# A change to a kernel

A Trainium2 kernel in Tile. Each change is traced through the code before it is run; then its result is given, and at the end why.

## The inputs

From the reference program:

~~~python
D_MODEL = 1024
BATCH = 1
SEQ = 1024
DEPTH = 2
GRID_W = 64
CTX_LEN = 256
N_EVEN = (DEPTH + 1) // 2
N_ODD = DEPTH // 2
EPS = 1e-6
ROPE_BASE = 10000.0
F32 = jnp.float32
S5_WIDTH = D_MODEL // 2
S5_GROUP = 16
S5_GROUPS = S5_WIDTH // S5_GROUP
S5_STATE = 64
MLA_HEADS = 8
MLA_NOPE = 64
MLA_ROPE = 32
MLA_V = 64
MLA_Q_RANK = D_MODEL // 4
MLA_KV_RANK = D_MODEL // 8
ATT_BLOCK = 128
EVEN_SIZES = (S5_WIDTH, MLA_Q_RANK, MLA_KV_RANK, MLA_ROPE)
EVEN_IN = sum(EVEN_SIZES)
EVEN_MIX = S5_WIDTH + MLA_HEADS * MLA_V
RET_HEADS = 4
RET_DK = 128
RET_DV = 128
RET_CHUNK = 128
RET_QK = RET_HEADS * RET_DK
RET_VW = RET_HEADS * RET_DV
RET_DECAY_OFFSETS = (0.0, 0.5)
HG_HEADS = 4
HG_DK = 128
HG_DV = 128
HG_CHUNK = 64
HG_QK = HG_HEADS * HG_DK
HG_VW = HG_HEADS * HG_DV
ODD_SIZES = (RET_QK, RET_QK, RET_VW, RET_VW, HG_QK, HG_QK, HG_QK, HG_VW, HG_VW)
ODD_IN = sum(ODD_SIZES)
ODD_MIX = RET_VW + HG_VW
D_FF = -(-8 * D_MODEL // (3 * 256)) * 256
~~~

The reference program's inputs, by name, type and shape:

~~~text
x: float32 [1, 1024, 1024]
c: float32 [1, 1024]
ctx: float32 [1, 256, 1024]
c_ctx: float32 [1024]
w_mod: float32 [2, 1024, 6144]
b_mod: float32 [2, 6144]
norm1_g: float32 [2, 1024]
norm2_g: float32 [2, 1024]
ffn_w1: float32 [2, 1024, 2816]
ffn_w3: float32 [2, 1024, 2816]
ffn_w2: float32 [2, 2816, 1024]
w_in_even: float32 [1, 1024, 928]
w_out_even: float32 [1, 1024, 1024]
s5_a_re: float32 [1, 2, 32, 64]
s5_a_im: float32 [1, 2, 32, 64]
s5_log_dt: float32 [1, 2, 32]
s5_b_re: float32 [1, 2, 32, 64, 16]
s5_b_im: float32 [1, 2, 32, 64, 16]
s5_c_re: float32 [1, 2, 32, 16, 64]
s5_c_im: float32 [1, 2, 32, 16, 64]
s5_d: float32 [1, 512]
s5_w_glu: float32 [1, 512, 512]
mla_q_norm: float32 [1, 256]
mla_w_uq: float32 [1, 256, 768]
mla_kv_norm: float32 [1, 128]
mla_w_ukv: float32 [1, 128, 1024]
w_in_odd: float32 [1, 1024, 4608]
w_out_odd: float32 [1, 1024, 1024]
ret_gn: float32 [1, 512]
hg_lb_logits: float32 [2, 512]
hg_gn: float32 [1, 512]
final_norm: float32 [1024]
~~~

## The kernel

This version passes the check below. Parts that the changes do not touch are left out, as marked.

~~~python
import itertools
import math
import types
import concourse.bass as bass
import concourse.tile as tile
from concourse import mybir
F32 = mybir.dt.float32
F32R = mybir.dt.float32r
I32 = mybir.dt.int32
AF = mybir.ActivationFunctionType
ALU = mybir.AluOpType
AX = mybir.AxisListType
PSUM = bass.MemoryType.PSUM
DRAM = bass.MemoryType.DRAM
P = 128
D = 1024
KT = D // P
CTX = 256
LAT = 1024
T = CTX + LAT
# ... lines 21 to 25 left out
SEGS = ((0, 256, 1), (256, 512, 0), (768, 512, 0))
HALF = (640, 512)
HSEGS = (((0, 384, 0), (384, 256, 0)), ((0, 384, 0), (384, 256, 1)))
QSEGS = ((0, 0, 384, 256), (0, 384, 256, 640), (1, 0, 384, 896), (1, 384, 256, 0))
NCH = T // 8
def build(tc, a):
    nc = tc.nc
    V, S, G, PE, Q = nc.vector, nc.scalar, nc.gpsimd, nc.tensor, nc.sync
    SC = 96.0 ** -0.5
    def tt(e, out, in0, in1, op):
        return e.tensor_tensor(out=out, in0=in0, in1=in1, op=op)
    def stt(out, in0, scalar, in1, op0, op1):
        return V.scalar_tensor_tensor(out=out, in0=in0, scalar=scalar, in1=in1, op0=op0, op1=op1)
    con = tc.alloc_tile_pool(name="con", bufs=1)
    big = tc.alloc_tile_pool(name="big", bufs=1)
    xpool = [None]
    def xa_tile(shape, dt, name):
        if xpool[0] is not None:
            xpool[0].release()
        xpool[0] = tc.alloc_tile_pool(name="xa_" + name, bufs=1, side="right", reuse_waits="tile")
        return xpool[0].tile(shape, dt, name=name)
    dram = tc.alloc_tile_pool(name="dram", bufs=1, space=DRAM)
    ident = con.tile([P, P], F32, name="ident")
    Q.dma_start(out=ident, in_=a["ident"])
    cols = con.tile([P, 64], F32, name="cols")
    Q.dma_start(out=cols, in_=a["cols"])
# ... lines 52 to 60 left out
    Q.dma_start(out=bmod, in_=a["bmod"])
    mod = con.tile([P, 2, 6, 2, KT], F32, name="mod")
# ... lines 63 to 68 left out
    Q.dma_start(out=cin, in_=a["cin"])
    cst = con.tile([P, KT, 32], F32, name="cst")
    V.memset(cst, 0.0)
    S.activation(out=cst[:, :, 0:2], in_=cin, func=AF.Silu)
# ... lines 73 to 76 left out
    S.activation(out=lb[:, 1:3], in_=lb[:, 1:3], func=AF.Exp)
    tt(V, lb[:, 2], lb[:, 1], lb[:, 2], ALU.add)
    V.reciprocal(out=lb[:, 2], in_=lb[:, 2])
    tt(V, lb[:, 0], lb[:, 1], lb[:, 2], ALU.mult)
    V.tensor_scalar(out=lb[:, 1], in0=lb[:, 0], scalar1=-1.0, scalar2=1.0, op0=ALU.mult, op1=ALU.add)
    def mod_done(l, part, ps, pp):
        sb = con.tile([P, 256], F32, name="modsb", tag="msb")
        S.copy(out=sb, in_=ps)
# ... lines 85 to 95 left out
        ps = []
# ... lines 97 to 132 left out
    def rsqrt(out, src, n, scale=1.0):
        v = con.tile([P, 8], F32, name="rsv", tag="rsv", bufs=2)[:, :n]
        V.tensor_scalar(out=v, in0=src, scalar1=scale, scalar2=EPS, op0=ALU.mult, op1=ALU.add)
        tt(G, out, v, nhalf[:, :n], ALU.pow)
    def rstd_col(acc, n, width, pp, tag="aux", bufs=1):
# ... lines 138 to 144 left out
    def rstd_bc(rs, n, pp, tag="aux", bufs=1):
        pr = pp.tile([P, 512], F32, name="prow", tag=tag, bufs=bufs)
# ... lines 147 to 151 left out
    def split(e_hi, hi, lo, src):
        if e_hi is S:
            S.copy(out=hi, in_=src)
        else:
            e_hi.tensor_copy(out=hi, in_=src)
        tt(V, lo, src, hi.bitcast(F32), ALU.subtract)
    def norm_parts(x, pr, l, ps_, pa, hi, lo, wp, seg, tag="sq", bufs=3, width=512):
        t0, n, m = seg
# ... lines 160 to 178 left out
    def norm_apply(x, pr, l, ps_, pa, hi, lo, wp, seg, tag="sq", bufs=2, width=512):
# ... lines 180 to 187 left out
        PE.matmul(ps, wh, xh, start=start, stop=False)
        PE.matmul(ps, wh, xl, start=False, stop=False)
        PE.matmul(ps, wl, xh, start=False, stop=stop)
# ... lines 191 to 193 left out
        return V.tensor_scalar(out=out, in0=in0, scalar1=s1, scalar2=s2, op0=op0, op1=op1)
# ... lines 195 to 220 left out
        are, aim = prm[:, 0], prm[:, 1]
        dt, w1, w2, w3, mag = [new() for _ in range(5)]
# ... lines 223 to 252 left out
        V.reciprocal(out=den, in_=den)
# ... lines 254 to 275 left out
        V.tensor_copy(out=L12[:, 1, 1], in_=pwi[:, 8])
# ... lines 277 to 318 left out
        Q.dma_start(out=m_d[:, d, :, g0:g0 + 4].rearrange("p i g j k -> p i (g j k)"), in_=bm)
# ... lines 320 to 345 left out
        Q.dma_start(out=dk, in_=a["s5_mask"])
# ... lines 347 to 362 left out
    sa = tc.alloc_tile_pool(name="s5a", bufs=1, side="right", reuse_waits="tile")
    pp = tc.alloc_tile_pool(name="p1", bufs=1, reuse_waits="tile", space=PSUM)
    wp = tc.alloc_tile_pool(name="w1", bufs=1, reuse_waits="tile")
    prm = sa.tile([P, 3, 32], F32, name="prm")
    Q.dma_start(out=prm, in_=a["s5_a"])
# ... lines 368 to 375 left out
        t0, n, m = seg
        Q.dma_start(out=x[:, :, t0:t0 + n], in_=a["xT"][:, :, t0:t0 + n])
    early = wp.tile([P, 5120], F32, name="early", tag="early")
    ring = itertools.cycle([early[:, D * i:D * i + D] for i in range(4)])
    us = itertools.cycle([early[:, 4096 + 512 * i:4608 + 512 * i] for i in range(2)])
    def wev(src, raws=None):
        wh = wp.tile([P, KT, P], F32R, name="wh", tag="wh", bufs=3)
        wl = wp.tile([P, KT, P], F32R, name="wl", tag="wl", bufs=3)
# ... lines 384 to 386 left out
        for i, raw in enumerate(raws):
# ... lines 388 to 394 left out
    def wev_all(src, raws=None):
# ... lines 396 to 399 left out
        def __init__(self, seg):
            self.seg, self.k = seg, 0
            self.acc = xpool[0].tile([P, 512], F32, name="acc", bufs=2)
# ... lines 403 to 413 left out
        def col(self):
            return rstd_col(self.acc, self.seg[1], 0, pp, "pt")
    def mm_k(ps, w, seg, k):
        t0, n, m = seg
        mm3(ps, w[0][:, k, :], w[1][:, k, :], hh[:, k, t0:t0 + n], hl[:, k, t0:t0 + n], k == 0, k == KT - 1)
    def proj_mm(w, seg):
        ps = pp.tile([P, 512], F32, name="psmm", tag="mm", bufs=3)[:, :seg[1]]
# ... lines 421 to 424 left out
        t0, n, m = seg
        uS = next(us)[:, :n].rearrange("p (s n) -> p s n", s=8)
        S.copy(out=uS.rearrange("p s n -> p n s")[:, :, ::-1], in_=ps.rearrange("p (n s) -> p n s", s=8))
        Q.dma_start(out=u_d[:, i, :, t0 // 8:(t0 + n) // 8].rearrange("s c n -> c s n"), in_=uS)
# ... lines 429 to 431 left out
        for _ in range(n):
# ... lines 433 to 436 left out
        for _ in range(n):
# ... lines 438 to 441 left out
        t0, n, m = seg
# ... lines 443 to 471 left out
        st = [Stats(seg) for seg in SEGS[:2]]
# ... lines 473 to 479 left out
        pr = rstd_bc(rs, CTX, pp)
# ... lines 481 to 495 left out
        Q.dma_start(out=bcb[:, :, 0:512], in_=a["s5_bc"][:, 0:2].rearrange("p f g k -> p f (g k)"))
        Q.dma_start(out=bcc[:, :, 0:512], in_=a["s5_bc"][:, 2:4].rearrange("p f g k -> p f (g k)"))
# ... lines 498 to 509 left out
        pr = rstd_bc(rs, 512, pp)
        fm(2)
        rs, prev = three(w, SEGS[1], pr, prev, st[2].col, lambda k: st[2].step(2 if k == 0 else 1 if k < 7 else 0))
        pr = rstd_bc(rs, 512, pp)
        fm(4)
        _, prev = three(w, SEGS[2], pr, prev, None, lambda k: None)
# ... lines 516 to 522 left out
    sb = tc.alloc_tile_pool(name="s5b", bufs=1, side="right", reuse_waits="tile")
    xpool[0] = None
# ... lines 525 to 529 left out
        for _ in range(n):
# ... lines 531 to 533 left out
    def raw():
        return sb.tile([P, KT, P], F32, name="wraw", tag="raw", bufs=3)
# ... lines 536 to 543 left out
        Q.dma_start(out=ug[16 * s:16 * s + 16], in_=u_d[s].rearrange("t (g k) n -> k (t g) n", k=16))
    Q.dma_start(out=ug_d, in_=ug)
    s5q(2)
    def lat_norm(seg):
        t0, n, m = seg
# ... lines 549 to 561 left out
    ws = [wev_all(a["w_even"][4 + i], [raw()]) for i in range(3)]
# ... lines 563 to 569 left out
    Q.dma_start(out=rope, in_=a["rope_m"])
    wkr = wp.tile([P, KT, 2, 64], F32R, name="wkr", tag="wh", bufs=3)
    rw = raw()[:, :, 0:64]
    Q.dma_start(out=rw, in_=a["w_kr"])
    split(S, wkr[:, :, 0], wkr[:, :, 1], rw)
    for (t0, n, m) in SEGS:
        ps = pp.tile([P, 512], F32, name="psmm", tag="mm", bufs=3)
# ... lines 577 to 583 left out
        S.copy(out=kt2[0:64, :n], in_=ps[64:128, :n])
# ... lines 585 to 590 left out
        S.copy(out=kt2[0:32, :n].bitcast(F32R), in_=kt1[0:32, :n])
        tt(V, kt1[0:32, :n], kt1[0:32, :n], kt2[0:32, :n], ALU.subtract)
        Q.dma_start(out=kr_d[0, :, tsl], in_=kt2[0:32, :n])
        Q.dma_start(out=kr_d[1, :, tsl], in_=kt1[0:32, :n])
# ... lines 595 to 599 left out
    for (src, th, tl) in ((a["w_uk"], ukh, ukl), (a["w_uv"], uvh, uvl)):
        rw = t512("wraw")
        Q.dma_start(out=rw, in_=src.rearrange("p h c -> p (h c)"))
# ... lines 603 to 608 left out
        Q.dma_start(out=ml[:, :gn], in_=min_d[:, d, g0:g0 + gn])
# ... lines 610 to 621 left out
    for j, (t0, n, m) in enumerate(SEGS):
# ... lines 623 to 628 left out
    Q.dma_start(out=wq, in_=a["w_uqr"])
# ... lines 630 to 632 left out
        for (t0, n, m) in SEGS:
# ... lines 634 to 662 left out
    def attention(wp, pp):
# ... lines 664 to 672 left out
        wx = [wp.tile([P, D], F32R, name=f"wx{i}") for i in range(4)]
# ... lines 674 to 687 left out
        def steps(n):
            for _ in range(n):
                i = next(scan, None)
                if i is not None:
                    s5_step(i)
        def w_unit(p):
            raw = wp.tile([P, 2, P], F32, name="wqr", tag="mo", bufs=2)
# ... lines 695 to 704 left out
        def q_unit(p, s):
            t0, n, m = SEGS[s]
            tsl = slice(t0, t0 + n)
            wh, wl = wqs[p % 2][:, 0], wqs[p % 2][:, 1]
# ... lines 709 to 719 left out
        def block(p, s, b):
            B = types.SimpleNamespace(p=p, s=s, b=b, ctx=s == 0, pt=[None] * 4, ph={})
            B.nk = 2 if B.ctx else 10
            B.st = wp.tile([P, 4, 4], F32, name="st", bufs=3)
# ... lines 724 to 739 left out
        def s_exp(B, j, sp):
            pt = wp.tile([P, T], F32, name="pt", bufs=8)
            for i, ps in enumerate(sp):
                if B.ctx:
                    o, st, dd = pt[:, i * CTX:(i + 1) * CTX], B.st[:, i, 3:4], den[:, B.p, i // 2, 8 + i % 2, 0:1]
                    B.pt[i] = o
                else:
                    o, st = pt[:, 512 * i:min(512 * i + 512, T)], B.st[:, j, 3:4]
# ... lines 748 to 774 left out
            of = wp.tile([P, 512], F32, name="of", bufs=2)
# ... lines 776 to 783 left out
        def o_load(*ps):
            if not flat:
                flat.extend(big.tile([P, KT * T], F32R, name=n, tag=t) for n, t in (("mh", "H1"), ("ml", "H0")))
# ... lines 787 to 839 left out
        def r_out(p0, p1):
            n = 20 * (p1 - p0)
            pr = pp.tile([P, 512], F32, name="pr", tag="S", bufs=4)[:, :P]
# ... lines 843 to 847 left out
        def y_load(i):
            ys.append(wp.tile([P, 8, NCH], F32, name="ys", tag="kb", bufs=4))
            Q.dma_start(out=ys[i].rearrange("p t n -> p (t n)"), in_=y_d[i])
        def y_gelu(i):
            yg.append(wp.tile([P, T], F32, name="yg", tag="pt", bufs=8))
            S.activation(out=yg[i].rearrange("p (n t) -> p t n", t=8), in_=ys[i], func=AF.Gelu_apprx_tanh)
        def y_split(i):
            tag, n = (("kb", 4), ("pt", 8))[i // 2]
            yh.append(wp.tile([P, T], F32R, name="yh", tag=tag, bufs=n))
            yl.append(wp.tile([P, T], F32R, name="yl", tag=tag, bufs=n))
# ... lines 858 to 866 left out
        slots = [(None, [(q_unit, 0, 1)])]
# ... lines 868 to 888 left out
        slots = slots[::-1]
        n = 0
        while slots or cq or px or pc or pd:
# ... lines 892 to 896 left out
            pair = cq.pop(0) if cq and (n > 5) else None
# ... lines 898 to 946 left out
        return yg, yh, yl, wx, [wp.tile([P, w], F32, name=n, bufs=2)[:, :512] for n, w in (("of", 512), ("mo", 576))]
# ... lines 948 to 953 left out
    wp = tc.alloc_tile_pool(name="w2b", bufs=1, reuse_waits="tile")
    pp = tc.alloc_tile_pool(name="p2b", bufs=1, reuse_waits="tile", space=PSUM)
    flat = []
    with tc.manual_schedule():
        yg, yh, yl, wx, sgs = attention(wp, pp)
# ... lines 959 to 965 left out
    xpool[0] = tc.alloc_tile_pool(name="nrm", bufs=1, side="right", reuse_waits="tile")
# ... lines 967 to 973 left out
        Q.dma_start(out=r0[j], in_=a["w_oe"][0, :, 4 * j:4 * j + 4])
    for i in range(4):
# ... lines 976 to 980 left out
        raw = wp.tile([P, 4, P], F32, name="wgr", tag="t2k", bufs=6)
        Q.dma_start(out=raw, in_=a["w_glu"][i])
        wh = wp.tile([P, 4, P], F32R, name="wgh", tag="t2k", bufs=6)
        wl = wp.tile([P, 4, P], F32R, name="wgl", tag="t2k", bufs=6)
        split(S, wh, wl, raw)
        for (hf, c0, n, t0) in QSEGS:
# ... lines 987 to 996 left out
    for t0, n, m in HSEGS[0]:
        pre.append(pp.tile([P, 512], F32, name="pso", tag="S", bufs=4))
# ... lines 999 to 1003 left out
    def wunit(src, rp=None):
        raw = rp.tile([P, KT, P], F32, name="fraw", bufs=4) if rp else ww.tile([P, KT, P], F32, name="wraw", tag="wr", bufs=2)
        Q.dma_start(out=raw, in_=src)
        wh = ww.tile([P, KT, P], F32R, name="wh", tag="wh", bufs=2)
        wl = ww.tile([P, KT, P], F32R, name="wl", tag="wl", bufs=2)
        split(S, wh, wl, raw)
        return wh, wl
    def two(n, l):
        xa_tile([P, 1], F32, "x%d" % l)
        return [xpool[0].tile([P, KT, n], F32, name=f"x{i}") for i in range(2)]
    class Acc:
        def __init__(self, pool, segs, pre=""):
            self.acc = [pool.tile([P, n], F32, name=f"acc{pre}{i}") for i, (t0, n, m) in enumerate(segs)]
            self.segs, self.rs = segs, [None] * len(segs)
        def add(self, i, xd, d, pool, e=G):
            t0, n, m = self.segs[i]
            src, acc = xd[:, t0:t0 + n], self.acc[i]
            if d == 0:
                S.activation(out=acc, in_=src, func=AF.Square)
            else:
                sq = pool.tile([P, XW], F32, name="sq", tag="pu", bufs=PUB)[:, :n]
                S.activation(out=sq, in_=src, func=AF.Square)
                tt(e, acc, acc, sq, ALU.add)
        def col(self, i, pp):
            self.rs[i] = rstd_col(self.acc[i], self.segs[i][1], 0, pp)
        def bc(self, i, pp):
            return rstd_bc(self.rs[i], self.segs[i][1], pp)
    MIXK = (4, 5, 6, 7, 0, 1, 2, 3)
    def out_proj(l, x, load, w, hi, lo, segs, acc, pool, pp, order, pre=(), late=None, rp=None, save=None):
        ws = [None] * len(pre)
        for d in range(KT):
            done = d < len(pre)
            while len(ws) < min(d + 2, KT):
                ws.append(wunit(w[len(ws)], rp if len(ws) > len(pre) + 1 else None))
            if not done:
                wh, wl = ws[d]
            load(d)
            if late and d == 2:
                late()
            for i, (t0, n, m) in enumerate(segs):
                tsl = slice(t0, t0 + n)
                if done:
                    ps = pre[d][i]
                else:
                    ps = pp.tile([P, 512], F32, name="pso", tag="p", bufs=6)
# ... lines 1049 to 1055 stand in the diff
        for i, (t0, n, m) in enumerate(segs):
            if i == 0:
                Q.dma_start(out=save, in_=x)
            acc.col(i, pp)
            pr = acc.bc(i, pp)
            for k in range(KT):
                h = x[:, k, t0:t0 + n]
                stt(h, h, mod[:, l, pa, m, k:k + 1], pr, ALU.mult, ALU.mult)
                S.activation(out=h, in_=h, func=AF.Identity, bias=mod[:, l, ps_, m, k:k + 1])
            yield
            yield
    def combos(x, nh, ops, xs):
        b11, b12 = x[:, 0:4, 0:nh], x[:, 0:4, nh:2 * nh]
        b21, b22 = x[:, 4:8, 0:nh], x[:, 4:8, nh:2 * nh]
        kk = [slice(0, 2), slice(2, 4)]
        def cut(i, src):
            for k in kk:
                split(S, ops[i][0][:, k], ops[i][1][:, k], src[:, k])
        def sub(out, in0, in1):
            for k in kk:
                tt(G, out[:, k], in0[:, k], in1[:, k], ALU.subtract)
        sub(b12, b12, b11)
        yield
        cut(0, b11)
        cut(1, b12)
        sub(b12, b22, b12)
        cut(2, b12)
        sub(b11, b12, b11)
        cut(3, b22)
        sub(b12, b21, b12)
        cut(4, b11)
        cut(5, b21)
        cut(6, b12)
        Q.dma_start(out=x, in_=xs)
        yield
    class Ffn:
        def __init__(self, l, nh, segs, ops, ring, pool, rpool, pp, fill=lambda raw: iter(())):
            self.l, self.nh, self.segs, self.ops, self.ring, self.pool, self.pp = l, nh, segs, ops, ring, pool, pp
            self.pend, self.rpool, self.tpool = None, rpool, pool
            self.fill = fill(self.raw)
            self.pre = [self.raws("ffn_w1", 0), self.raws("ffn_w3", 0)]
        def wsplit(self, src, s0=0):
# ... lines 1098 to 1101 left out
        def raw(self, src):
            r = self.rpool.tile([P, KT, P], F32, name="fraw", bufs=4)
            Q.dma_start(out=r if len(src.shape) == 3 else r.rearrange("p k c -> p (k c)"), in_=src)
            return r
        def raws(self, n, j):
            return [self.raw(a[n][self.l, 2 * j + i]) for i in range(2)]
        def wset(self, n, j):
            r1, r2 = self.pre.pop(0) if self.pre else self.raws(n, j)
            a11, a12, a21, a22 = r1[:, 0:4], r1[:, 4:8], r2[:, 0:4], r2[:, 4:8]
            s = [self.pool.tile([P, 4, P], F32, name="fsum", bufs=2) for _ in range(2)]
            w = [self.wsplit(a11)]
            tt(G, s[0], a21, a22, ALU.add)
            w.append(self.wsplit(s[0]))
            tt(G, s[1], s[0], a11, ALU.subtract)
            w.append(self.wsplit(s[1]))
            tt(G, s[0], a12, s[1], ALU.subtract)
            w.append(self.wsplit(s[0]))
            tt(G, a21, a11, a21, ALU.subtract)
            w.append(self.wsplit(a21))
            w.append(self.wsplit(a12))
            w.append(self.wsplit(a22))
            return w
        def ps(self):
            return self.pp.tile([P, 512], F32, name="psf", tag="p", bufs=6)
        def tmp(self):
            return self.tpool.tile([P, XW], F32, name="pu", tag="pu", bufs=PUB)[:, :self.nh]
        def seven(self, w, o, done, order=range(7)):
            nh = self.nh
            A, B, C = [self.ps()[:, :nh] for _ in range(3)]
            def prod(ps, i, start):
                (wh, wl), (xh, xl) = w[i], self.ops[i]
                for k in range(4):
                    mm = [(wh, xh), (wh, xl), (wl, xh)]
                    for j, (u, v) in enumerate(mm):
                        PE.matmul(ps, u[:, k], v[:, k], start=start and k == 0 and j == 0, stop=(k == 3 and j == 2),
                                  skip_group_check=True)
            p1, p5, u2, u3 = [self.tmp() for _ in range(4)]
            def step(i):
                if i == 0:
                    prod(A, 0, True)
                    S.copy(out=p1, in_=A)
                elif i == 1:
                    prod(C, 1, True)
                    S.copy(out=p5, in_=C)
                elif i == 2:
                    prod(B, 2, True)
                    tt(V, u2, p1, B, ALU.add)
                elif i == 3:
                    prod(C, 3, False)
                    tt(V, o[0], u2, C, ALU.add)
                    done(1, o[0])
                elif i == 4:
                    prod(B, 4, False)
                    tt(V, u3, p1, B, ALU.add)
                    tt(G, o[2], u3, p5, ALU.add)
                    done(3, o[2])
                elif i == 5:
                    prod(A, 5, False)
                    done(0, A)
                else:
                    prod(B, 6, False)
                    tt(V, o[1], p1, B, ALU.add)
                    done(2, o[1])
            for i in order:
                step(i)
        def pair(self, j):
            nh = self.nh
            s = self.pool.tile([P, 4, nh], F32, name="s")
            c = self.pool.tile([P, 3, nh], F32, name="c")
            g = [self.pool.tile([P, 4, nh], F32R, name=n) for n in ("gh", "gl")]
            self.seven(self.wset("ffn_w1", j), [s[:, i] for i in (1, 2, 3)],
                       lambda i, v: S.activation(out=s[:, i], in_=v, func=AF.Silu))
            self.w2()
            if 0 < j < NF // 2 - 1:
                next(self.fill, None)
            def gate(i, v):
                tt(G if i and j < NF // 2 - 1 else V, s[:, i], s[:, i], v, ALU.mult)
                split(S, g[0][:, i], g[1][:, i], s[:, i])
            self.seven(self.wset("ffn_w3", j), [c[:, i] for i in range(3)], gate)
            g = [v.rearrange("p (f t) n -> p f (t n)", f=2) for v in g]
            self.pend = j, g
        def w2_load(self):
            j, g = self.pend
            r = [self.raw(a["ffn_w2"][self.l, (2 * j + i) * P:(2 * j + i + 1) * P]) for i in range(2)]
            return [[self.wsplit(r[i][:, 4 * h:4 * h + 4]) for i in range(2)] for h in range(2)]
        def w2_units(self, w, units):
            g, x = self.pend[1], self.x
            ps = [self.ps() for _ in units]
            for f in range(2):
                for u, (i, d) in enumerate(units):
                    t0, n, m = self.p_segs[i]
                    wh, wl = w[d // 4][f]
                    mm3(ps[u][:, :n], wh[:, d % 4], wl[:, d % 4], g[0][:, f, t0:t0 + n], g[1][:, f, t0:t0 + n],
                        f == 0, f == 1)
            for u, (i, d) in enumerate(units):
                t0, n, m = self.p_segs[i]
                xd = x[:, d, t0:t0 + n]
                stt(xd, ps[u][:, :n], mod[:, self.l, 5, m, d:d + 1], xd, ALU.mult, ALU.add)
# ... lines 1200 to 1204 left out
                for u in us[first:]:
                    self.w2_units(w, [u])
            self.pend = None
        def run(self, p, x, mid):
            self.x, self.p_segs = x, self.segs[p]
            for j in range(NF // 2):
# ... lines 1211 to 1218 stand in the diff
            if i not in self.w:
                r1, r2 = self.r
                a11, a12, a21, a22 = r1[:, 0:4], r1[:, 4:8], r2[:, 0:4], r2[:, 4:8]
                if i == 1:
                    src = self.f.fsum()
# ... lines 1224 to 1230 stand in the diff
                    src = self.s[0]
                    tt(G, src, a12, self.s[1], ALU.subtract)
                elif i == 4:
                    src = a21
                    tt(G, src, a11, a21, ALU.subtract)
                else:
                    src = {0: a11, 5: a12, 6: a22}[i]
                o = next(self.f.ring)
                o = [o[:, 512 * i:512 * i + 512].rearrange("p (k c) -> p k c", c=P) for i in range(2)]
                split(S, o[0], o[1], src)
                self.w[i] = o
            return self.w[i]
    class Gate:
        def __init__(self, l, nh, ops, ring, raw):
            self.l, self.nh, self.ops, self.ring, self.rawt = l, nh, ops, ring, raw
            self.pre = []
            self.pre = [[self.raw(a[n][l, i]) for i in range(2)] for n in ("ffn_w1", "ffn_w3")]
        def pools(self, spool, tpool, pp):
            self.spool, self.tpool, self.pp = spool, tpool, pp
        def raw(self, src):
            r = self.rawt()
            Q.dma_start(out=r if len(src.shape) == 3 else r.rearrange("p k c -> p (k c)"), in_=src)
# ... lines 1253 to 1260 stand in the diff
                if n not in st:
                    st[n] = self.pp.tile([P, 512], F32, name="psf", tag="p", bufs=6)[:, :nh]
                return st[n]
            def tmp(n):
                st[n] = self.spool.tile([P, nh], F32, name="pu", bufs=3)
                return st[n]
            def prod(n, i, start):
                (wh, wl), (xh, xl) = w.get(i), self.ops[i]
                for k in range(4):
                    for j, (u, v) in enumerate([(wh, xh), (wh, xl), (wl, xh)]):
                        PE.matmul(ps(n), u[:, k], v[:, k], start=start and k == 0 and j == 0, stop=(k == 3 and j == 2),
                                  skip_group_check=True)
                return st[n]
            def step(i):
                if i == 0:
                    v = prod("A", 0, True)
                    S.copy(out=tmp("p1"), in_=v)
                elif i == 1:
                    v = prod("C", 1, True)
                    S.copy(out=tmp("p5"), in_=v)
                elif i == 2:
                    tt(V, o[0], st["p1"], prod("B", 2, True), ALU.add)
                elif i == 3:
                    tt(V, o[0], o[0], prod("C", 3, False), ALU.add)
                    done(1, o[0])
                elif i == 4:
                    tt(V, o[2], st["p1"], prod("B", 4, False), ALU.add)
                    tt(G, o[2], o[2], st["p5"], ALU.add)
                    done(3, o[2])
                elif i == 5:
                    done(0, prod("A", 5, False))
                else:
# ... lines 1293 to 1299 stand in the diff
            c = []
            def gate(i, v):
                tt(V, s[:, i], s[:, i], v, ALU.mult)
                have.add(i)
                if i == 3:
                    store(3, b22)
                if i in (1, 3) and {1, 3} <= have:
                    tt(G, c[3], b22, b12, ALU.subtract)
# ... lines 1308 to 1351 stand in the diff
            q, c = {0: (0, 0), 5: (1, 0), 6: (1, 512)}[i]
# ... lines 1353 to 1374 stand in the diff
        v = [t[:, i:i + n] for t, t0, t1 in parts for i in range(t0, t1 - n + 1, n)]
        return v[:c]
    def stats(acc, segs, x, pool):
        for d in range(0, KT, 2):
            for d in (d, d + 1):
                for i in range(len(segs)):
                    acc.add(i, x[:, d], d, pool)
            yield
    def mix2(*v):
        return [x for y in zip(*v) for x in y]
    XW, PUB = 384, 5
    x_d = dram.tile([P, KT, T], F32, name="x_d")
    xs_d = dram.tile([2, P, KT, HALF[0]], F32, name="xs_d")
    x = two(HALF[0], 2)
    wf = tc.alloc_tile_pool(name="w5", bufs=1, reuse_waits="tile")
    pp = tc.alloc_tile_pool(name="p5", bufs=1, reuse_waits="tile", space=PSUM)
    opx = wf.tile([P, 7680], F32R, name="opx")
    accs = [Acc(xpool[0], HSEGS[0])]
    fr = tc.alloc_tile_pool(name="fr", bufs=1, side="right", reuse_waits="tile")
    for _ in range(4):
        fr.tile([P, KT, P], F32, name="fraw", bufs=4)
    v = slots([(opx, 0, 7680), (flat[0], 0, 5120), (flat[1], 0, 5120)], 1280, 14)
    ops = [[v[2 * i + j].rearrange("p (k t) -> p k t", k=4) for j in range(2)] for i in range(7)]
    rs = mix2(*[slots([(f, 5120, 10240)], 1024, 5) for f in flat])
    ww = tc.alloc_tile_pool(name="ww", bufs=1, reuse_waits="tile")
    for p in range(2):
        if p:
            accs.append(Acc(xpool[0], HSEGS[p]))
        def load(d):
            if p == 0:
                Q.dma_start(out=x[0][:, d], in_=a["xT"][:, d, CTX:CTX + HALF[0]])
            else:
                Q.dma_start(out=x[1][:, d, 0:384], in_=a["xT"][:, d, CTX + HALF[0]:T])
                Q.dma_start(out=x[1][:, d, 384:], in_=a["xT"][:, d, 0:CTX])
        out_proj(0, x[p], load, a["w_oe"], mh[p], ml[p], HSEGS[p], accs[p], ww, pp, OK, () if p else [pre])
        if p == 0:
            for _ in itertools.chain(prep(0, 3, 4, x[0], accs[0], HSEGS[0], xs_d[0], pp), combos(x[0], 320, ops, xs_d[0])):
                pass
    ww.release()
    wp = tc.alloc_tile_pool(name="w5b", bufs=1, reuse_waits="tile")
# ... lines 1415 to 1420 left out
    acc = Acc(xpool[0], HSEGS[0])
# ... lines 1422 to 1424 left out
    f.ring = iter(rs[6:])
    w2 = f.w2_load()
    for k in range(KT):
        S.copy(out=hh[0][:, k], in_=x[0][:, k])
        tt(G if k % 2 else V, hl[0][:, k], x[0][:, k], hh[0][:, k].bitcast(F32), ALU.subtract)
    acc = Acc(xpool[0], HSEGS[1])
    with tc.manual_schedule(engines={PE.engine}):
# ... lines 1432 to 1439 left out
        pr = acc.bc(0, pp)
    norm_apply(x[1], pr, 1, 0, 1, hh[1], hl[1], wp, HSEGS[1][0], "pu", PUB, XW)
    Q.dma_start(out=x_d[:, :, HALF[0]:], in_=x[1])
# ... lines 1443 to 1446 left out
    ww = tc.alloc_tile_pool(name="ww", bufs=1, reuse_waits="tile")
    with tc.tile_pool(name="w6b", bufs=1, reuse_waits="tile") as wp, tc.tile_pool(name="p6b", bufs=2, reuse_waits="tile", space=PSUM) as pp:
# ... lines 1449 to 1466 left out
        with tc.manual_schedule(engines={PE.engine}):
# ... lines 1468 to 1478 left out
        Q.dma_start(out=hmf, in_=a["hg_mask"])
# ... lines 1480 to 1622 left out
        for h in range(4):
# ... lines 1624 to 1657 left out
            if h == 3:
                flat = [big.tile([P, KT * T], F32R, name="mix", tag=t) for t in ("H1", "H0")]
# ... lines 1660 to 1710 left out
    XW, PUB = 512, 5
    LH = ((0, 512, 0),)
    xpool[0].release()
    hold = tc.alloc_tile_pool(name="hold", bufs=1, side="right", reuse_waits="tile")
# ... lines 1715 to 1717 left out
    xpool[0] = tc.alloc_tile_pool(name="x8", bufs=1, side="right", reuse_waits="tile")
    x = [xpool[0].tile([P, KT, 512], F32, name=f"x{i}") for i in range(2)]
    wp = tc.alloc_tile_pool(name="w8", bufs=1, reuse_waits="tile")
    pp = tc.alloc_tile_pool(name="p8", bufs=1, reuse_waits="tile", space=PSUM)
# ... lines 1722 to 1724 left out
    pairs = [(part(opx, 0), part(opx, 1)), (part(flat[0], 0), part(flat[1], 0)), (part(flat[0], 1), part(flat[1], 1)),
             (part(flat[0], 4), part(flat[1], 4)), (part(flat[0], 2), part(flat[1], 2)), (part(opx, 2), part(opx, 3)),
             (part(flat[0], 3), part(flat[1], 3))]
    ops = [[v.rearrange("p (k t) -> p k t", k=4) for v in hl_] for hl_ in pairs]
# ... lines 1729 to 1732 left out
    kk = [slice(0, 2), slice(2, 4)]
    def cut(i, src):
        for k in kk:
            split(S, ops[i][0][:, k], ops[i][1][:, k], src[:, k])
    def sub(out, in0, in1):
        for e, k in zip((V, G), kk):
            tt(e, out[:, k], in0[:, k], in1[:, k], ALU.subtract)
    def normed(p, pr, ks):
        for k in ks:
            h = x[p][:, k]
            stt(h, h, mod[:, 1, 4, 0, k:k + 1], pr, ALU.mult, ALU.mult)
            S.activation(out=h, in_=h, func=AF.Identity, bias=mod[:, 1, 3, 0, k:k + 1])
    b11, b12, b21, b22 = x[0][:, 0:4], x[1][:, 0:4], x[0][:, 4:8], x[1][:, 4:8]
    g_d = dram.tile([7, NF // 2, P, 512], F32, name="g_d")
    fraw = lambda: hold.tile([P, KT, P], F32, name="fraw", bufs=4)
    slots8 = []
    first = [part(flat[i], 4)[:, c:c + 1024] for i in range(2) for c in (0, 1024)]
    for p in range(2):
        acc = Acc(hold, LH)
        out_proj(1, x[p], lambda d: Q.dma_start(out=x[p][:, d], in_=x_d[:, d, 512 * p:512 * p + 512]),
                 a["w_oo"], mh[p], ml[p], LH, acc, wp, pp, MIXK, () if p else [[v] for v in pre], None if p else mix_b, hold,
                 lambda d: Q.dma_start(out=xs_d[p, :, d, 0:512], in_=x[p][:, d]))
        if p == 0:
            acc.col(0, pp)
            normed(0, acc.bc(0, pp), range(KT))
# ... lines 1758 to 1809 stand in the diff
        h, l = v[:, 0:512], v[:, 512:1024]
        Q.dma_start(out=l.bitcast(F32), in_=g_d[i, j])
        split(S, h, l, l.bitcast(F32))
        return h, l
    def mms(o, w, xx, b, t0, n, first, last):
        (wh, wl), (h, l) = [v[:, P * b:P * b + P] for v in w], [v[:, t0:t0 + n] for v in xx]
        PE.matmul(o, wh, h, start=first, stop=False, skip_group_check=True)
        PE.matmul(o, wh, l, start=False, stop=False, skip_group_check=True)
        PE.matmul(o, wl, h, start=False, stop=last, skip_group_check=True)
    accs = [hold.tile([P, 512], F32, name=n) for n in ("acc0", "sum1")]
    def put(o, d, t0, n):
        xk = xo[:, d, t0:t0 + n]
        stt(xk, o, mod[:, 1, 5, 0, d:d + 1], xk, ALU.mult, ALU.add)
    def stat(d, t0, n, e=G):
        xk = xo[:, d, t0:t0 + n]
# ... lines 1825 to 1827 left out
        else:
            sq = fsum()[:, :n]
            S.activation(out=sq, in_=xk, func=AF.Square)
            tt(e, acc, acc, sq, ALU.add)
    def col(t0, n):
        return rstd_col(accs[t0 // 512][:, t0 % 512:t0 % 512 + n], n, 0, pp, "o", 8)
    def scale(t0, n, rs):
        pr = rstd_bc(rs, n, pp, "o", 8)
        prs = fsum()[:, :n]
        S.copy(out=prs, in_=pr)
        for k in (5, 0, 6, 1, 7, 2, 3, 4):
            xk = xo[:, k, t0:t0 + n]
            if k > 4:
                tt(G, xk, xk, prs, ALU.mult)
                S.activation(out=xk, in_=xk, func=AF.Copy, scale=fng[:, k:k + 1])
            else:
                stt(xk, xk, fng[:, k:k + 1], pr, ALU.mult, ALU.mult)
# ... lines 1845 to 1861 stand in the diff
                if i == 6 and j == 1:
                    rs = col(512, 512)
                if i == 6 and j == 3:
                    scale(512, 512, rs)
            for t0, n in ((0, 256), (256, 256)) if i == 6 else ((0, 512),):
# ... lines 1867 to 1874 stand in the diff
                        stat(4 + b, t0, n, V if t0 else G)
                        if t0 and b == 1:
                            rs = col(0, 256)
                        if t0 and b == 3:
                            scale(0, 256, rs)
        scale(256, 256, col(256, 256))
    pp.release()
    xb.release()
    wr.release()
    hold.release()
    finish(con, big, dram)
def finish(*pools):
    for p in reversed(pools):
        p.release()
def _rope(dim):
    import numpy as np
    rows = LAT // 64
    r, col = np.meshgrid(np.arange(rows, dtype=np.float32), np.arange(64, dtype=np.float32), indexing="ij")
    quarter = dim // 4
    inv = np.float32(10000.0) ** (-np.arange(quarter, dtype=np.float32) / np.float32(quarter))
    ang = np.concatenate([r.reshape(-1, 1) * inv, col.reshape(-1, 1) * inv], axis=-1).astype(np.float32)
    return np.cos(ang).T.astype(np.float32), np.sin(ang).T.astype(np.float32)
# ... lines 1897 to 1933 left out
def _lay(inp):
# ... lines 1935 to 1957 left out
    wr = np.stack([wq[..., 64:], wq[..., 64 + sw]], 3).reshape(2, P, 2, 4, 2, 32)
# ... lines 1959 to 1996 left out
~~~

## The check

Each version is built for the chip and then run in the instruction-level simulator with its race detector on. The run must end, and the outputs must be finite and agree with the reference within bounds. A version can fail by a data race, a semaphore race, a deadlock, NaN or inf, wrong values, a read of memory that it has not written, or a refusal by the build. The simulator fills memory that was never written with NaN and refuses most reads of bytes that still belong to an earlier tile. Tile gives a tile its slot at its first write; tiles of one tag take their slots in the order in which the code first writes them, while other ready work may be reordered; a deadlock over slots is found when the kernel is built.

## Change 1, to the kernel above

~~~diff
--- before.py
+++ after.py
@@ -1049,7 +1049,7 @@
                     for k in order:
                         mm3(ps[:, :n], wh[:, k], wl[:, k], hi[:, k, tsl], lo[:, k, tsl], k == order[0], k == order[-1])
                 stt(x[:, d, tsl], ps[:, :n], mod[:, l, 2, m, d:d + 1], x[:, d, tsl], ALU.mult, ALU.add)
-                acc.add(i, x[:, d], d, pool)
+                acc.add(i, x[:, d], d, pool, V if d == KT - 1 else G)
             if save:
                 save(d)
     def prep(l, ps_, pa, x, acc, segs, save, pp):
@@ -1211,8 +1211,8 @@
                 self.pair(j)
                 next(mid, None)
     class WSet:
-        def __init__(self, f, n, j):
-            self.f, self.s = f, []
+        def __init__(self, f, n, j, place=False):
+            self.f, self.s, self.place = f, [], place
             self.r = f.pre.pop(0) if f.pre else [f.raw(a[n][f.l, 2 * j + i]) for i in range(2)]
             self.w = {}
         def get(self, i):
@@ -1224,7 +1224,7 @@
                     tt(G, src, a21, a22, ALU.add)
                     self.s.append(src)
                 elif i == 2:
-                    src = self.f.fsum()
+                    src = self.s[0] if self.place else self.f.fsum()
                     tt(G, src, self.s[0], a11, ALU.subtract)
                     self.s.append(src)
                 elif i == 3:
@@ -1253,8 +1253,8 @@
             return r
         def fsum(self):
             return self.spool.tile([P, 4, P], F32, name="fsum", bufs=2)
-        def wset(self, n, j):
-            return WSet(self, n, j)
+        def wset(self, n, j, place=False):
+            return WSet(self, n, j, place)
         def seven(self, w, o, done):
             nh, st = self.nh, {}
             def ps(n):
@@ -1293,7 +1293,7 @@
                     tt(V, o[1], st["p1"], prod("B", 6, False), ALU.add)
                     done(2, o[1])
             return step
-        def pair(self, j, store, head=None, mid=None):
+        def steps(self, store, ws):
             nh, have = self.nh, set()
             s = self.spool.tile([P, 4, nh], F32, name="s", bufs=1)
             b11, b12, b21, b22 = [s[:, n] for n in range(4)]
@@ -1308,44 +1308,39 @@
                     store(4, c[3])
                 if i == 0:
                     store(0, b11)
-                if i < 2 or i == 3:
-                    if {0, 1, 3} <= have:
-                        tt(G, b12, b12, b11, ALU.subtract)
-                        store(1, b12)
-                        tt(G, c[4], c[3], b11, ALU.add)
-                        store(2, c[4])
-                else:
+                if i == 2:
                     store(5, b21)
                     tt(G, c[3], b21, c[4], ALU.subtract)
                     store(6, c[3])
+                elif {0, 1, 3} <= have:
+                    tt(G, b12, b12, b11, ALU.subtract)
+                    store(1, b12)
+                    tt(G, c[4], c[3], b11, ALU.add)
+                    store(2, c[4])
             def silu(i, v):
                 S.activation(out=s[:, i], in_=v, func=AF.Silu)
-            args = ([s[:, i] for i in (1, 2, 3)], silu), (c, gate)
-            st = [self.seven(w, *v) for w, v in zip(head, args)] if head else []
-            for t in st:
-                t(0)
-                t(5)
-            if head:
-                yield
-            ct = self.tpool.tile([P, 5, nh], F32, name="c")
-            c.extend(ct[:, i] for i in range(5))
-            for n, v in zip(("ffn_w1", "ffn_w3"), args):
-                w = None if head else self.wset(n, j)
-                t = st.pop(0) if head else self.seven(w, *v)
-                for i in range(0 if head else 7):
-                    w.get(i)
-                for i in (1, 2, 3, 4, 6) if head else range(7):
-                    t(i)
-                if mid and n == "ffn_w1":
+            def late():
+                ct = self.tpool.tile([P, 5, nh], F32, name="c")
+                c.extend(ct[:, i] for i in range(5))
+            return self.seven(ws[0], [s[:, i] for i in (1, 2, 3)], silu), self.seven(ws[1], c, gate), late
+        def pair(self, j, store, ws=(None, None), mid=None):
+            ws = [w or self.wset(n, j) for n, w in zip(("ffn_w1", "ffn_w3"), ws)]
+            t1, t3, late = self.steps(store, ws)
+            late()
+            for u in range(2):
+                for i in range(7):
+                    ws[u].get(i)
+                for i in range(7):
+                    (t1, t3)[u](i)
+                if mid and u == 0:
                     mid()
-            yield
     W2_ORDER = (0, 5, 1, 3, 2, 4, 6)
-    def w2_op(l, i, j, raw, fsum, slot, t_d):
+    def w2_op(l, i, j, raw, fsum, slot, stash):
         wh, wl = slot[:, 0:512], slot[:, 512:1024]
         w = a["ffn_w2"][l, 2 * j * P:(2 * j + 2) * P].rearrange("(f p) c -> p f c", p=P)
+        t = stash and stash[:, 512 * j:512 * j + 512]
         if i == 2:
-            Q.dma_start(out=wl.bitcast(F32), in_=t_d[1, j])
-            split(S, wh, wl, wl.bitcast(F32))
+            split(S, wh, wl, t)
             return wh, wl
         r = raw().rearrange("p (f k) c -> p f (k c)", f=2)
         if i in (0, 5, 6):
@@ -1353,22 +1348,18 @@
             Q.dma_start(out=r[:, 0], in_=w[:, q, c:c + 512])
             src = r[:, 0]
         elif i == 1:
-            src = fsum()
             Q.dma_start(out=r, in_=w[:, :, 512:])
-            tt(G, src, r[:, 0], r[:, 1], ALU.add)
-            Q.dma_start(out=t_d[0, j], in_=src)
+            tt(G, t, r[:, 0], r[:, 1], ALU.add)
+            src = t
         elif i == 4:
             src = fsum()
             Q.dma_start(out=r.rearrange("p f c -> p (f c)"), in_=w[:, 0])
             tt(G, src, r[:, 0], r[:, 1], ALU.subtract)
         else:
-            src, s = raw().rearrange("p (f k) c -> p f (k c)", f=2)[:, 0], fsum()
-            Q.dma_start(out=r[:, 1], in_=t_d[0, j])
-            Q.dma_start(out=r[:, 0], in_=w[:, 0, 0:512])
-            Q.dma_start(out=src, in_=w[:, 1, 0:512])
-            tt(G, s, r[:, 1], r[:, 0], ALU.subtract)
-            Q.dma_start(out=t_d[1, j], in_=s)
-            tt(G, src, src, s, ALU.subtract)
+            Q.dma_start(out=r, in_=w[:, :, 0:512])
+            tt(G, t, t, r[:, 0], ALU.subtract)
+            src = r[:, 1]
+            tt(G, src, src, t, ALU.subtract)
         split(S, wh, wl, src)
         return wh, wl
     def slots(parts, n, c):
@@ -1758,52 +1749,111 @@
             cut(0, b11)
             cut(5, b21)
     f = Gate(1, 512, ops, itertools.chain(first, (v for v in iter(lambda: next(slots8[0]), None))), fraw)
-    w1, w3 = [f.wset(n, 0) for n in ("ffn_w1", "ffn_w3")]
+    w1, w3 = [f.wset(n, 0, True) for n in ("ffn_w1", "ffn_w3")]
     for w in (w1, w3):
         for i in (0, 5):
             w.get(i)
     wp.release()
     ww.release()
     wr = tc.alloc_tile_pool(name="wr8", bufs=1, reuse_waits="tile")
+    for _ in range(2):
+        wr.tile([P, 4, P], F32, name="fsum", bufs=2)
     ring = [wr.tile([P, 1024], F32R, name=f"ring{i}") for i in range(4)]
-    for n, w, b in (("fsum", 512, 2), ("s", 2048, 1), ("pu", 512, 3)):
+    for n, w, b in (("s", 2048, 1), ("pu", 512, 3)):
         for _ in range(b):
             wr.tile([P, w], F32, name=n, bufs=b)
     f.pools(wr, None, pp)
+    slots8.append(itertools.cycle(ring))
     store = lambda j: lambda i, v: Q.dma_start(out=g_d[i, j], in_=v)
-    pair0 = f.pair(0, store(0), (w1, w3))
-    next(pair0)
-    acc.col(0, pp)
-    pr = acc.bc(0, pp)
-    normed(1, pr, range(4))
-    sub(b12, b12, b11)
-    cut(1, b12)
-    normed(1, pr, range(4, KT))
-    sub(b12, b22, b12)
-    cut(2, b12)
-    sub(b11, b12, b11)
-    cut(3, b22)
-    sub(b12, b21, b12)
-    cut(4, b11)
-    cut(6, b12)
-    xpool[0].release()
-    f8 = tc.alloc_tile_pool(name="f8", bufs=1, side="right", reuse_waits="tile")
-    ring2 = [f8.tile([P, 1024], F32R, name=f"ring2{i}") for i in range(5)]
-    slots8.append(itertools.cycle(ring + ring2))
-    f.tpool = f8
-    next(pair0)
+    t1, t3, late = f.steps(store(0), (w1, w3))
+    sh = lambda k: mod[:, 1, 3, 0, k:k + 1]
+    def nrm(k):
+        stt(x[1][:, k], x[1][:, k], mod[:, 1, 4, 0, k:k + 1], pr, ALU.mult, ALU.mult)
+    def bias(k):
+        S.activation(out=x[1][:, k], in_=x[1][:, k], func=AF.Identity, bias=sh(k))
+    def cutk(i, src, u, e=V):
+        h, l, v = ops[i][0][:, kk[u]], ops[i][1][:, kk[u]], src[:, kk[u]]
+        S.copy(out=h, in_=v)
+        return lambda: tt(e, l, v, h.bitcast(F32), ALU.subtract)
+    def subk(out, in0, in1):
+        for e, k in zip((V, G), kk):
+            tt(e, out[:, k], in0[:, k], in1[:, k], ALU.subtract)
+    w1.get(1)
+    with tc.manual_schedule(engines={e.engine for e in (PE, V, S, G)}):
+        t1(0)
+        acc.col(0, pp)
+        t1(5)
+        pr = acc.bc(0, pp)
+        t3(0)
+        lo = []
+        for k in range(4):
+            nrm(k)
+            stt(b12[:, k], b12[:, k], sh(k), b11[:, k], ALU.add, ALU.subtract)
+            if k % 2:
+                lo.append(cutk(1, b12, k // 2))
+            if k == 2:
+                lo.pop()()
+        nrm(4)
+        lo.pop()()
+        bias(4)
+        t3(5)
+        w3.get(1)
+        t1(1)
+        for k in (5, 6, 7):
+            nrm(k)
+            bias(k)
+        t3(1)
+        w1.get(2)
+        subk(b12, b22, b12)
+        lo = [cutk(2, b12, u) for u in range(2)]
+        for v in lo:
+            v()
+        w3.get(2)
+        t1(2)
+        lo = [cutk(3, b22, u, (V, G)[u]) for u in range(2)]
+        for v in lo:
+            v()
+        subk(b11, b12, b11)
+        w1.get(3)
+        late_ = [cutk(4, b11, u, (V, G)[u]) for u in range(2)]
+        w3.get(3)
+        for v in late_:
+            v()
+        subk(b12, b21, b12)
+        lo = [cutk(6, b12, u, (V, G)[u]) for u in range(2)]
+        xpool[0].release()
+        f8 = tc.alloc_tile_pool(name="f8", bufs=1, side="right", reuse_waits="tile")
+        ring2 = [f8.tile([P, 1024], F32R, name=f"ring2{i}") for i in range(5)]
+        f.tpool = f8
+        late()
+        t3(2)
+        t1(3)
+        w1.get(4)
+        t3(3)
+        w3.get(4)
+        for v in lo:
+            v()
+        t1(4)
+        w1.get(6)
+        t3(4)
+        w3.get(6)
+        slots8[0] = itertools.cycle(ring2 + ring)
+        n1 = f.wset("ffn_w1", 1)
+        for i in range(5):
+            n1.get(i)
+        t1(6)
+        t3(6)
     for j in range(1, NF // 2):
-        next(f.pair(j, store(j)))
+        f.pair(j, store(j), (n1 if j == 1 else None, None))
     f8.release()
-    slots8[0] = itertools.cycle(ring + [v[:, c:c + 1024] for v in pairs[6] for c in (0, 1024)])
     pp.release()
     xb = tc.alloc_tile_pool(name="xb", bufs=1, side="right", reuse_waits="tile")
     xo = xb.tile([P, KT, LAT], F32, name="xo")
-    for t in range(2):
-        Q.dma_start(out=xo[:, :, 512 * t:512 * t + 512], in_=xs_d[t, :, :, 0:512])
     pp = tc.alloc_tile_pool(name="p9", bufs=1, reuse_waits="tile", space=PSUM)
     bank = lambda: pp.tile([P, 512], F32, name="pso", tag="o", bufs=8)
-    xslots = itertools.cycle([v[:, c:c + 1024] for hl_ in pairs[:6] for v in hl_ for c in (0, 1024)])
+    xslots = itertools.cycle([v[:, c:c + 1024] for i in (0, 5) for v in pairs[i] for c in (0, 1024)])
+    wslots = [itertools.cycle(ring + [v[:, c:c + 1024] for i in (3, 1, 2) for v in pairs[i] for c in (0, 1024)])]
+    p1s = wr.tile([P, 4, 512], F32, name="s", bufs=1)
     fsum = lambda: wr.tile([P, 4, P], F32, name="fsum", bufs=2).rearrange("p k c -> p (k c)")
     def x_op(i, j):
         v = next(xslots)
@@ -1845,17 +1895,26 @@
         for k in range(0, KT, 2):
             Q.dma_start(out=a["out"][:, k:k + 2, t0:t0 + n], in_=xo[:, k:k + 2, t0:t0 + n])
     NJ, NT = NF // 2, 3
-    t_d = dram.tile([2, NJ, P, 512], F32, name="t_d")
-    DEST = {0: (1, 2, 3), 5: (0,), 1: (3,), 3: (1,), 2: (1,), 4: (3,), 6: (2,)}
+    DEST = {5: 0, 1: 3, 3: 1, 2: 1, 4: 3, 6: 2}
     DONE = {5: (0, 0), 2: (0, 512), 4: (4, 512)}
-    with tc.manual_schedule(engines={PE.engine}):
+    stash = None
+    with tc.manual_schedule(engines={PE.engine, Q.engine}):
         for i in W2_ORDER:
             if i in (0, 1, 2):
                 ps = [bank() for _ in range(4)]
+            if i == 1:
+                stash = big.tile([P, KT * T], F32, name="stash", tag="H0")
+                wslots[0] = itertools.cycle(ring + [flat[0][:, c:c + 1024] for c in range(0, 10240, 1024)])
             new, end = i in (0, 1, 2), i in (5, 3, 6)
+            u = DEST.get(i, 0)
             wx = [None] * NJ
             for j in range(NJ):
-                wx[j] = w2_op(1, i, j, fraw, fsum, next(slots8[0]), t_d), x_op(i, j)
+                wx[j] = w2_op(1, i, j, fraw, fsum, next(wslots[0]), stash), x_op(i, j)
+                if i in (0, 5, 1, 3) and j % 2 and j < 8:
+                    q, d = divmod({0: 0, 5: 3, 1: 1, 3: 2}[i], 2)
+                    d = 4 * q + j // 2
+                    t = {0: 0, 5: 1, 1: 1, 3: 0}[i]
+                    Q.dma_start(out=xo[:, d, 512 * t:512 * t + 512], in_=xs_d[t, :, d, 0:512])
                 if j < NJ - NT:
                     for b in range(4):
                         mms(ps[b], *wx[j], b, 0, 512, new and j == 0, False)
@@ -1867,8 +1926,13 @@
                 for b in range(4):
                     for j in range(NJ - NT, NJ):
                         mms(ps[b][:, t0:t0 + n], *wx[j], b, t0, n, False, end and j == NJ - 1)
-                    for u in DEST[i]:
-                        put(ps[b][:, t0:t0 + n], 4 * (u // 2) + b, 512 * (u % 2) + t0, n)
+                    if i == 0:
+                        S.copy(out=p1s[:, b], in_=ps[b])
+                        continue
+                    put(ps[b][:, t0:t0 + n], 4 * (u // 2) + b, 512 * (u % 2) + t0, n)
+                    if i in (1, 3, 2):
+                        q = {1: 3, 3: 2, 2: 1}[i]
+                        put(p1s[:, b], 4 * (q // 2) + b, 512 * (q % 2), 512)
                     if i in DONE:
                         stat(DONE[i][0] + b, DONE[i][1], 512)
                     if i == 6:
~~~

### Trace

1. Hunks in order.
- out_proj: the last `acc.add` runs on V.
- WSet: gains `place`; with it, `get(2)` reuses `self.s[0]`. `wset` passes it on.
- Gate: `pair` is split into `steps` and `pair`. The gate conditions are reordered, and `late()` makes the `c` tile.
- w2_op: DRAM `t_d` is replaced by an SBUF `stash`.
- Gate set-up: `fsum` placeholders move ahead of `ring`, and `slots8` is filled early with `ring`.
- Pair 0: now interleaved by hand under `manual_schedule` for PE, V, S and G. `xpool[0].release()` and `f8` sit in its middle, and `n1` is preloaded.
- Tail: xo loads become piecewise, with `wslots`, `xslots`, `p1s` (tag `s`), stash on tag `H0` and Q also manual. DEST becomes single-valued.

2. out_proj. `acc` and `sq` are SBUF fp32, and V may write both. At d = 7 the engine change leaves a tracked dependency on G's sum from d = 6. This closes.

3. Does `place` change values? `get(1)` makes s0 = a21+a22 and splits it. `get(2)` writes s0 = s0-a11 in place and appends the same tile. `get(3)` writes s0 = a12-s[1], where s[1] is s0. The old code also overwrote s[0] at that point. Values hold, and the elementwise in-place operand pairs are aligned. One `fsum` slot each for w1 and w3 fits bufs=2, and n1 takes the two only after `w3.get(3)`.

4. Weight slots in pair 0. The four `first` parts serve get(0) and get(5) of both sets. Then w1.get(1)=ring0, w3.get(1)=ring1, w1.get(2)=ring2, w3.get(2)=ring3, w1.get(3)=ring0 (t1(1) already issued), w3.get(3)=ring1 (t3(1) issued), w1.get(4)=ring2 (t1(2) issued), w3.get(4)=ring3 (t3(2) issued), w1.get(6)=ring0 (t1(3) issued) and w3.get(6)=ring1 (t3(3) issued). n1.get(0..4) takes ring20 to ring24. Every rewrite follows its last reader in the written order, so this closes.

5. PSUM of tag `p`, bufs=6. A1, A3, C1, C3, B1 and B3 are at most six tiles. Both A tiles are also done after step 5. The supply suffices.

6. Temporaries of tag `pu`: how many live at once? The context line is `st[n] = self.spool.tile([P, nh], F32, name="pu", bufs=3)`, and the placeholders say `("pu", 512, 3)`. Each `seven` has its own `st`, and steps 0 and 1 each do `S.copy(out=tmp(...), in_=v)`.
- t1(0) writes p1 of w1, slot 1. Its last read is in t1(6), `tt(V, o[1], st["p1"], ...)`.
- t3(0) writes p1 of w3, slot 2. Its last read is in t3(6).
- t1(1) writes p5 of w1, slot 3. Its last read is in t1(4), `tt(G, o[2], o[2], st["p5"], ...)`.
- t3(1) writes p5 of w3, a fourth tile of the same tag.

The old order ran steps 0 and 5 of both sets, then all of t1 and only then t3(1). There the peak was p1, p1, p5 = 3, and t1(4) and t1(6) had freed two slots before the fourth tile.

7. Can the fourth tile wait its slot out? Its earliest free slot comes from t1(4). The written order after t3(1) is `w1.get(2)`, the operand cuts, `w3.get(2)`, t1(2), ..., t1(3), `w1.get(4)`, ..., t1(4). ScalarE is in the manual set, so the t3(1) copy stands on S ahead of the S.copy inside `split` of `w1.get(2)`, and ahead of `w1.get(4)`'s splits. t1(4) needs `prod("B", 4, False)`, which needs the high half that S writes in `w1.get(4)`. S therefore waits for a slot whose release needs work behind S in its fixed order. The skill's PSUM page also states that the ScalarE queue is strict FIFO. Could another slot free instead? p1 of w1 needs t1(6), whose weights come from `w1.get(6)`, and p1 of w3 needs t3(6); both are later still. The wait is a closed cycle on every schedule.

8. Could the sharing of `pu` be defeated by a different pool or size? `f.pools(wr, None, pp)` sets spool=wr for both calls, and `steps` calls `self.seven` twice on the same Gate. All four tiles have the same name, shape and pool. The cycle stands.

9. Use of x[1] after its pool's release. `lo = [cutk(6, b12, u, ...)]` is built, then `xpool[0].release()` runs, and later `for v in lo: v()` reads b12. `late()` makes `c` in f8 and t3(2) writes c[0] before that. x8 is 32 KiB, while f8 is 20+10 KiB in the same right-side space, so an overlap of `c` with x[1] is likely. If the release covers all accessors, t3(2) on V waits for a V instruction behind it, a second cycle. It would come after the one in step 7 in issue order.

10. Tail. P1 reaches quadrants 3, 2 and 1 through p1s at i = 1, 3 and 2. xo quadrants load as 0 at i=0, 3 at i=5, 1 at i=1 and 2 at i=3, each before or in the pass whose put reads it. Product 5 goes to quadrant 0 through the accumulating bank, and S.copy reads p1 between groups. DONE at 5, 2 and 4 follows the last put of each quadrant. The arithmetic holds.

11. Stash. NJ=11, so 5632 of 10240 columns are used. For i=3, t = t-w(0) and src = w(1)-t equal the old s and src. At i=1 the old `H0` tile's users (pairs 3, 1 and 2 of `wslots`) are all issued, and xslots lies in opx only. This closes.

12. Ranking. The fourth `pu` tile against three slots, under a fixed S order, is certain and is met when slots are assigned at build. The late reads of x[1] point to the same kind of failure or to an overlap, and come after it. The forecast is a deadlock over slots.

Verdict before the run: it deadlocks (chance of passing: 4 in 100).

### Result

The version deadlocked.

~~~text
DeadlockException: Deadlock detected!
Tile fraw_24984 (needed by I-24985, InstDMACopy from kernel.py::1252) is waiting for a slot of tag 'fraw' (without tag= or offset=, a tile's tag is its name) of pool 'hold' (bufs=4); all of that tag's slots are held by fraw_24674, fraw_24676, fraw_24678, fraw_24680.
Tile pu_24835 (needed by I-24836, InstTensorCopy from kernel.py::1280) is waiting for a slot of tag 'pu' (without tag= or offset=, a tile's tag is its name) of pool 'wr8' (bufs=3); all of that tag's slots are held by pu_24725, pu_24767, pu_24814.
If the tiles on a line above must be live at the same time, raise bufs= for their tag or give some of them another tag.
  line 2056, in kernel: with tile.TileContext(nc, schedule_with_timeline_sim=True) as tc:
~~~

## Trying a fix

Steps 6 and 7 hold: pu_24835, needed by I-24836, is the fourth tile at bufs=3; fraw_24984 is `n1` behind it. Storing `p5` in `o[2]` where it exists leaves three without more SBUF. Step 9's likely second cycle is mended by moving the `lo` loop before the release.

~~~diff
--- before.py
+++ after.py
@@ -1278,5 +1278,6 @@
                 elif i == 1:
                     v = prod("C", 1, True)
-                    S.copy(out=tmp("p5"), in_=v)
+                    st["p5"] = o[2] if o else tmp("p5")
+                    S.copy(out=st["p5"], in_=v)
                 elif i == 2:
                     tt(V, o[0], st["p1"], prod("B", 2, True), ALU.add)
@@ -1285,6 +1286,6 @@
                     done(1, o[0])
                 elif i == 4:
-                    tt(V, o[2], st["p1"], prod("B", 4, False), ALU.add)
-                    tt(G, o[2], o[2], st["p5"], ALU.add)
+                    tt(V, o[2], st["p5"], prod("B", 4, False), ALU.add)
+                    tt(G, o[2], o[2], st["p1"], ALU.add)
                     done(3, o[2])
                 elif i == 5:
@@ -1822,4 +1823,6 @@
         subk(b12, b21, b12)
         lo = [cutk(6, b12, u, (V, G)[u]) for u in range(2)]
+        for v in lo:
+            v()
         xpool[0].release()
         f8 = tc.alloc_tile_pool(name="f8", bufs=1, side="right", reuse_waits="tile")
@@ -1832,6 +1835,4 @@
         t3(3)
         w3.get(4)
-        for v in lo:
-            v()
         t1(4)
         w1.get(6)
~~~

In pair 0 `t1(1)` now writes `s[:, 3]`, unused until `t1(4)`, so `pu` holds two `p1` and one `p5`. `c` is empty at `t3(1)`, which keeps its own tile. The sum changes only its rounding order, and no space is added. All reads of `x[1]` now precede `f8`. The main risk is a fault in the tail or in the left-out lines that the deadlock hid. Chance of passing: 77 in 100.

The patched version passed the check.

The pass confirms that three `pu` slots suffice once `p5` goes to `o[2]`, and that the `fraw` wait went with it; the patched version was not run on a chip. The patch cures the fault. It gives up some freedom: in `pair`, `s` and `c` are first written a step earlier, and in pair 0 the last `lo` subtractions stand before `t3(2)`. No run tested the `lo` move alone, so the second cycle is unproven.

## Why change 1 failed

The rule comes from the code and the message: under a fixed engine order, the release that a tile waits for must not need work behind the waiter on its engine. Before the change, the three slots were protected by order: all of the w1 steps were written before t3(1), so a slot could free first.

In `pair` the w1 steps still all precede the w3 steps; only pair 0 interleaves them.

On a chip. The build stops while the instructions are being ordered, so no program exists and nothing reaches a chip.

The trace in hindsight. The forecast was right. Steps 6 and 7 decided it. One phrase of step 10 is false: `S.copy` does not read p1 between groups. Of these two products `new` holds only for i = 0 and `end` only for i = 5, so products 0 and 5 form one accumulation group, and the copy reads its partial sum. That has no part in this failure. The `fraw` wait was not foreseen.

Step 9 rested on a likely overlap of `c` with x[1]. The message does not report that cycle, and the patched version does not have it, because `for v in lo: v()` now runs before `xpool[0].release()`. Whether the old place of that loop would stop a build on its own was not run. The patched version passed with the tail of steps 10 and 11 unchanged, so nothing there fails the check.

To carry over. When two instances of a step sequence are interleaved under a manual engine order, count the temporaries of each tag live across both, and check that the release each new tile waits for does not depend on work later in the same engine's order.
